# A change to a kernel

A Trainium2 kernel in Tile. Each change is traced through the code before it is run; then its result is given, and at the end why.

## The inputs

From the reference program:

~~~python
D_MODEL = 1024
BATCH = 1
SEQ = 1024
DEPTH = 2
GRID_W = 64
CTX_LEN = 256
EPS = 1e-6
POOL_WINDOWS = (2, 4, 8, 16)
POOL_GROUP = D_MODEL // 16
POOL_WIDTH = len(POOL_WINDOWS) * POOL_GROUP
DIFF_HEAD_DIM = 64
DIFF_V_DIM = 2 * DIFF_HEAD_DIM
DIFF_HEADS = (D_MODEL - POOL_WIDTH) // DIFF_V_DIM
DIFF_WIDTH = DIFF_HEADS * DIFF_V_DIM
QK_WIDTH = DIFF_HEADS * 2 * DIFF_HEAD_DIM
EVEN_IN_WIDTH = POOL_WIDTH + 2 * QK_WIDTH + DIFF_WIDTH
SPLIT_IDX = [POOL_WIDTH, POOL_WIDTH + QK_WIDTH, POOL_WIDTH + 2 * QK_WIDTH]
KV_START = POOL_WIDTH + QK_WIDTH
Q_BLOCK = 128
ROPE_THETA = 10000.0
ROPE_AXIS_PAIRS = DIFF_HEAD_DIM // 4
CHUNK = 128
SG_WIDTH = 2 * D_MODEL
SG_GROUPS = 8
SG_GROUP_DIM = SG_WIDTH // SG_GROUPS
FFN_HIDDEN = 4 * D_MODEL
kernel_name = 'hybrid_pool_diffattn_sgmlp_prefix_dit'
_first_inputs = setup_inputs
_narrow_inputs = setup_inputs
~~~

The reference program's inputs, by name, type and shape:

~~~text
x: float32 [1, 1024, 1024]
c: float32 [1, 1024]
ctx: float32 [1, 256, 1024]
c_ctx: float32 [1024]
ada_w: float32 [2, 1024, 6144]
ada_b: float32 [2, 6144]
norm_mix_g: float32 [2, 1024]
norm_ffn_g: float32 [2, 1024]
ffn_w1: float32 [2, 1024, 4096]
ffn_w2: float32 [2, 4096, 1024]
ev_w_in: float32 [1, 1024, 2560]
ev_w_out: float32 [1, 1024, 1024]
pool_w: float32 [1, 4, 64, 64]
pool_scale: float32 [1, 256]
q_norm_g: float32 [1, 64]
k_norm_g: float32 [1, 64]
lam_q1: float32 [1, 64]
lam_k1: float32 [1, 64]
lam_q2: float32 [1, 64]
lam_k2: float32 [1, 64]
sub_norm_g: float32 [1, 128]
od_w_in: float32 [1, 1024, 4096]
sg_ln_g: float32 [1, 2048]
sg_ln_b: float32 [1, 2048]
sg_w: float32 [1, 8, 128, 128]
sg_b: float32 [1, 8, 128]
od_w_out: float32 [1, 2048, 1024]
~~~

## The kernel

This version passes the check below. Parts that the changes do not touch are left out, as marked.

~~~python
from contextlib import ExitStack, contextmanager
import numpy as np
import concourse.bass as bass
import concourse.tile as tile
from concourse import mybir
from concourse.masks import make_identity
F32 = mybir.dt.float32
F32R = mybir.dt.float32r
AF = mybir.ActivationFunctionType
ALU = mybir.AluOpType
AX = mybir.AxisListType
PSUM = bass.MemoryType.PSUM
DRAM = bass.MemoryType.DRAM
P = 128
D = 1024
SEQ = 1024
CTX = 256
NK = SEQ + CTX
HEADS = 6
FF = 4096
EPS = 1e-6
LAM_INIT = 0.2
NT = SEQ // P
KT = D // P
POOL_WIDTH = 256
QK = 768
SGW = 2048
OPENING = (
    "x0 s0 x1 x2 s1 x3 v1 x4 s2 T1 v2 s3 s4 x5 s5 v3 x6 v4 t2 v5 t3 s6 x7 T4 l0 v0 T5 w0 v6 l1 s7 v7 y0 "
    "T0 q0 a0 b0 a1 l2 T6 w1 r0 x8 g0 s8 a2 b1 t7 m0 b2 l3 g1 a3 g2 r4 l4 m1 h2 b3 h0 x9 a4 g3 w2 r1 m2 "
    "l5 b4 r3 a5 v8 l6 h3 m3 h1 b5 g4 w3 g5 h4 a6 l7 m4 r5 b6 s9 r2 v9 a7 h5 b7 T8 g6 g7 m5 T9 h6 n0 n3 "
    "n1 h7 n2 "
).split()
class Net:
    def __init__(self, tc, ins, out):
# ... lines 36 to 39 left out
        E = mybir.EngineType
# ... lines 41 to 43 left out
    def group(self, fn):
        fn()
        ready = []
        for p in self.pend:
            p[0] -= 1
            if p[0] <= 0:
                ready.append(p)
        self.pend = [p for p in self.pend if p[0] > 0]
        for p in ready:
            p[1]()
    def later(self, fn, delay=1):
        self.pend.append([delay, fn])
    def flush(self):
        while self.pend:
            self.group(lambda: None)
    def name(self, s):
        self.n += 1
        return f"{s}_{self.n}"
    def w_tile(self, shape):
        return self.wpool.tile(shape, F32R, tag="w", name=self.name("w"))
    def stage(self, shape):
        return self.spool.tile(shape, F32, tag="s", name=self.name("s"))
    def xt(self, shape, dt=F32):
        return self.xpool.tile(shape, dt, tag="x", name=self.name("x"))
    def ps(self, shape):
        return self.pspool.tile(shape, F32, tag="mm", bufs=self.n_mm, name=self.name("ps"))
    def tr(self, shape):
        return self.pspool.tile(shape, F32, tag="tr", bufs=self.n_tr, name=self.name("tr"))
    def bank(self, shape, tag):
        return self.bpool.tile(shape, F32, tag=tag, bufs=1, name=self.name(tag))
    def small(self, shape, tag, bufs=4):
        return self.smalls.tile(shape, F32, tag=tag, bufs=bufs, name=self.name(tag))
    def split(self, hi, lo, src):
        nc = self.nc
        nc.scalar.copy(out=hi, in_=src)
        nc.vector.tensor_sub(lo, src, hi.bitcast(F32))
    def split_ps(self, hi, lo, src, parts):
        nc = self.nc
        for h, l, x in parts(hi, lo, src):
            r = self.tr([P, 512]).rearrange("p (a n) -> p a n", a=x.shape[1])
            nc.scalar.copy(out=r.bitcast(F32R), in_=x)
            nc.vector.tensor_sub(l, x, r)
        nc.scalar.copy(out=hi, in_=src)
    def load_split(self, src, shape, scale=None, mk=None):
        nc = self.nc
        mk = mk or self.w_tile
        raw = self.stage(shape)
        nc.sync.dma_start(out=raw, in_=src)
        if scale is not None:
            nc.vector.tensor_mul(raw, raw, scale)
        hi, lo = mk(shape), mk(shape)
        self.split(hi, lo, raw)
        return hi, lo
    def mm3(self, ps, a, b, first, last, more=False):
        nc = self.nc
        (ah, al), (bh, bl) = a, b
        nc.tensor.matmul(ps, ah, bh, start=first, stop=False, skip_group_check=more)
        nc.tensor.matmul(ps, ah, bl, start=False, stop=False, skip_group_check=more)
        nc.tensor.matmul(ps, al, bh, start=False, stop=last, skip_group_check=more)
    def ada_row(self, l, part):
        return self.ad_d[l, 2 * part:2 * part + 2, :].rearrange("(o a) n -> o (a n)", o=1).broadcast_to([P, 1024])
    def row_tile(self, src=None):
        t = self.rpool.tile([P, 1024], F32, tag="row", name=self.name("row"))
        if src is not None:
            self.nc.scalar.dma_start(out=t, in_=src)
        return t
    def rows_mod(self, gain, l, sh, sc):
        a = self.row_tile(self.ada_row(l, sc))
        b = self.row_tile(self.ada_row(l, sh))
        g = self.stage([P, 1024])
# ... lines 114 to 116 left out
    def ada_gen(self, l, g, mk, ahead=False):
        nc = self.nc
        bias = self.stage([P, 512])
# ... lines 120 to 123 left out
        ps = self.tr([P, 512])
        for k in range(KT):
            ts = []
            for hf in range(2):
                t = mk([P, 1024])
                c0 = g * 2048 + hf * 1024
                nc.sync.dma_start(out=t, in_=self.i["ada_w"][l, k * P:(k + 1) * P, c0:c0 + 1024])
                ts.append(t)
            if ahead:
                yield
            for j in range(4):
                nc.tensor.matmul(ps[32 * j:32 * j + 32, :], self.cstat[:, k, :], ts[j // 2][:, (j % 2) * 512:(j % 2) * 512 + 512],
                                 start=(k == 0), stop=(k == KT - 1), tile_position=(0, 32 * j))
            if k < KT - 1 and not ahead:
                yield
# ... lines 139 to 143 left out
        if not ahead:
            yield
    def ada_all(self, items, mk):
        for l, g in items:
            yield from self.ada_gen(l, g, mk, True)
    def ada_tile(self, shape):
        return self.rpool.tile(shape, F32, tag="row", name=self.name("ad"))
    def rstd(self, ss, scale, n=1, tag="rstd"):
        nc = self.nc
        r = self.small([P, n], tag)
# ... lines 154 to 171 stand in the diff
                for k in range(4):
                    nc.tensor.transpose(out=ps[:, k, :], in_=h[:, (g * 4 + k) * P:(g * 4 + k + 1) * P], identity=self.ident)
                dh = H[0][g][:, :, t0:t0 + P]
                dl = H[1][g][:, :, t0:t0 + P]
                nc.scalar.copy(out=dh, in_=ps)
                nc.vector.tensor_sub(dl, ps, dh.bitcast(F32))
        self.later(trans, delay)
    def build(self):
        tc, nc = self.tc, self.nc
        with ExitStack() as es:
            self.es = es
            E = es.enter_context
            pool = lambda name, bufs=1, **kw: E(tc.tile_pool(name=name, bufs=bufs, **kw))
            self.const = pool("const")
            self.mv = self.const.tile([P, NT, 2], F32, name="mv")
            self.lnr = self.const.tile([P, NT], F32, name="lnr")
            self.smalls = pool("smalls", 4)
            self.rpool = pool("rows", 3)
# ... lines 190 to 197 left out
            self.hid_d = self.dram.tile([FF // 256, P, 2, SEQ], F32, name="hid_d")
            self.x_d = self.dram.tile([NT, P, D], F32, name="x_d")
            self.vv_d = self.dram.tile([NT, 4, P, 512], F32, name="vv_d")
# ... lines 201 to 211 left out
            self.h0 = E(tc.tile_pool(name="h0", bufs=1, reuse_waits="tile"))
            H, X = self.phase3()
            H, X = self.ffn(0, H, self.next_l1)
            self.w1_pre = []
            H, X = self.layer1(H)
            self.ffn(1, H, None)
    def new_h(self, c):
        p = self.h0 if c == 0 else self.h1
        return tuple([self.big(p, [P, 4, 512]) for _ in range(2)] for _ in range(2))
    def big(self, pool, shape, dt=F32R):
        return pool.tile(shape, dt, tag="h", bufs=4, name=self.name("h"))
    @staticmethod
    def hk(H, c, k):
        return H[c][0][k // 4][:, k % 4, :], H[c][1][k // 4][:, k % 4, :]
    def phase01(self):
        tc, nc, I = self.tc, self.nc, self.i
        const = self.const
        crow = self.stage([P, P])[0:40]
        nc.sync.dma_start(out=crow[0:8], in_=I["c"].rearrange("o (k p) -> (o k) p", p=P))
        nc.sync.dma_start(out=crow[8:16], in_=I["c_ctx"].rearrange("(k p) -> k p", p=P))
        nc.sync.dma_start(out=crow[16:24], in_=I["norm_mix_g"][0].rearrange("(k p) -> k p", p=P))
        nc.sync.dma_start(out=crow[24:40], in_=I["ada_b"][0, 0:2048].rearrange("(k p) -> k p", p=P))
# ... lines 234 to 238 left out
        ps = self.tr([P, 40])
# ... lines 240 to 246 left out
        with ExitStack() as es:
            hp = es.enter_context(tc.tile_pool(name="p1h", bufs=1))
            H = [(hp.tile([P, KT, 512], F32R, name=f"hh{c}"), hp.tile([P, KT, 512], F32R, name=f"hl{c}")) for c in range(2)]
            XT = {}
            def xhat(src, key, t, n):
                x = self.xt([P, D])
                nc.sync.dma_start(out=x, in_=src[t * P:(t + 1) * P, :])
                def stat():
                    ss = self.small([P, 1], "ss")
                    nc.scalar.activation(sq, x, AF.Square, accum_out=ss)
                    nc.scalar.activation(ss, ss, AF.Sqrt, bias=self.eps, scale=1.0 / D)
                    return ss
                def scale(r):
# ... lines 260 to 264 left out
                def trans(eng=1):
                    o = (t * P) % n
                    for g in range(2):
                        ps = self.bank([P, 4, P], "pv") if g else self.tr([P, 4, P])
                        for k in range(4):
                            nc.tensor.transpose(out=ps[:, k, :], in_=x[:, (g * 4 + k) * P:(g * 4 + k + 1) * P], identity=self.ident)
                        for k2 in range(2):
                            kk = g * 2 + k2 if n == 512 else g
                            dst = XT[key][kk]
# ... lines 274 to 278 left out
                return stat, scale, trans
            for c in range(2):
                XT[c] = [self.wpool.tile([P, 2, 512], F32, tag="w", name=self.name("xT")) for _ in range(4)]
            A = const.tile([P, 2, KT], F32, name="acol")
            B = const.tile([P, 2, KT], F32, name="bcol")
            def hchunk(key, dst, n, off, ks=range(KT)):
                for k in ks:
                    src = XT[key][k // 2][:, k % 2, :] if n == 512 else XT[key][k // 4][:, k % 4, :]
                    nc.gpsimd.tensor_scalar(src, src, A[:, off, k:k + 1], B[:, off, k:k + 1], op0=ALU.mult, op1=ALU.add)
                    self.split(dst[0][:, k, :], dst[1][:, k, :], src)
            tp = self.tok
            er = ExitStack()
            wx = er.enter_context(tc.tile_pool(name="p1w", bufs=5, reuse_waits="tile", side="right"))
            w0, heads = [], []
            aps = self.bank([P, KT, 2, 2], "tr")
            sel = const.tile([P, 2], F32, name="sel")
            nc.vector.tensor_reduce(sel, self.ident.rearrange("p (j r) -> p r j", j=4)[:, 0:2], axis=AX.X, op=ALU.add)
            first = [self.ps([P, 384]) for _ in range(4)]
            with tc.tile_pool(name="ada0", bufs=3, reuse_waits="tile", side="right") as ap:
                ada, xs, rr, rope = {}, [], [], []
                sq = ap.tile([P, D], F32, tag="sq", bufs=1, name="sq")
                def load(k):
                    ada[k] = []
                    for part in range(2):
                        t = ap.tile([P, KT, P], F32, tag="ad", name=self.name("ad")) if part else self.ada_tile([P, KT, P])
                        c0 = part * D + k * P
                        nc.sync.dma_start(out=t, in_=I["ada_w"][0, :, c0:c0 + P].rearrange("(k p) e -> p k e", p=P))
                        ada[k].append(t)
                def cols(k):
# ... lines 308 to 313 left out
                    R = ap.tile([P, 2, P], F32, tag="R", bufs=2, name=self.name("R"))
                    nc.scalar.copy(out=R, in_=ps)
                    ada[k] = R
                def gains(k):
                    R = ada[k]
# ... lines 319 to 322 left out
                def prods(k, tiles=range(4)):
                    hi, lo = w0[k // 2]
# ... lines 325 to 327 left out
                ops = {"x": lambda k: xs.append(xhat(I["x"][0], k // 4, k, 512) if k < NT else xhat(I["ctx"][0], 2, k - NT, CTX)),
# ... lines 329 to 338 left out
            ad = self.ada_all(((0, 1), (0, 2)), self.ada_tile)
            wt = w0
            for h in range(HEADS):
# ... lines 342 to 344 left out
                if h < HEADS - 1:
# ... lines 346 to 349 left out
                    wt = self.head_weights(h + 1, wx, kks=range(1 if h == HEADS - 3 else 3))
# ... lines 351 to 366 left out
    def misc_consts(self):
        nc, I, const = self.nc, self.i, self.const
# ... lines 369 to 372 left out
        ps = self.tr([P, 11])
# ... lines 374 to 385 left out
    def rope_tables(self):
        nc, I = self.nc, self.i
# ... lines 388 to 402 left out
        ops = []
# ... lines 404 to 418 left out
    def head_weights(self, h, wx, wt=None, kks=range(4)):
        nc = self.nc
        wt = [] if wt is None else wt
        in_wx = (range(5), (7,), range(4), (0, 7), range(5), ())[h]
        src = self.i["ev_w_in"][0][:, POOL_WIDTH:].rearrange("(k p) (s e) -> p k s e", p=P, s=3)
        sh = [P, 2, 3 * P]
        for kk in kks:
            raw = self.stage([P, 2, 3, P])
            for k2 in range(2):
                nc.sync.dma_start(out=raw[:, k2], in_=src[:, 2 * kk + k2, :, h * P:(h + 1) * P])
            hi, lo = (wx.tile(sh, F32R, tag="wx", name=self.name("wx")) if i in in_wx else self.w_tile(sh) for i in (2 * kk, 2 * kk + 1))
# ... lines 430 to 432 left out
    def in_head(self, h, H, HC, tp, wt, ad, first):
        nc = self.nc
        def tok(c, i, st):
            t = c * 4 + i
            done = first and c == 0
            ps = first[i] if done else self.ps([P, 384])
            def main():
                for k in range(0 if done else KT):
                    hi, lo = wt[k // 2]
                    self.mm3(ps, (H[c][0][:, k, i * P:(i + 1) * P], H[c][1][:, k, i * P:(i + 1) * P]),
                             (hi[:, k % 2, :], lo[:, k % 2, :]), k == 0, k == KT - 1)
# ... lines 444 to 471 left out
        def ctok(i, st):
            ps = self.ps([P, 256])
            def main():
                for k in range(KT):
                    hi, lo = wt[k // 2]
                    self.mm3(ps, (HC[0][:, k, i * P:(i + 1) * P], HC[1][:, k, i * P:(i + 1) * P]),
                             (hi[:, k % 2, P:], lo[:, k % 2, P:]), k == 0, k == KT - 1)
# ... lines 479 to 513 left out
    def pool_branch(self, H, then):
        nc, I = self.nc, self.i
        W = I["ev_w_in"][0]
        wt = [self.load_split(W[kk * 512:(kk + 1) * 512, 0:POOL_WIDTH].rearrange("(k p) e -> p k e", p=P), [P, 4, 256])
              for kk in range(2)]
        self.merged_raw = {}
        raw = self.stage([P, 2, P])
# ... lines 521 to 527 left out
        PAD = 8
        L = SEQ + 2 * PAD
        mid = slice(PAD, PAD + SEQ)
        for ct in range(2):
# ... lines 532 to 535 left out
            for c in range(2):
                ps = self.ps([P, 512])
                def main():
                    for k in range(KT):
                        hi, lo = wt[k // 4]
                        self.mm3(ps, (hi[:, k % 4, ct * P:(ct + 1) * P], lo[:, k % 4, ct * P:(ct + 1) * P]),
                                 (H[c][0][:, k, :], H[c][1][:, k, :]), k == 0, k == KT - 1)
# ... lines 543 to 605 left out
    def attention(self, ha, hb):
# ... lines 607 to 609 left out
        for s in range(n + 7):
# ... lines 611 to 640 left out
            more = q >= 2 and p in pairs
# ... lines 642 to 664 left out
    def head_load(self, h, hp, hd):
        nc = self.nc
        qs = hp.tile([P, 2, SEQ], F32R, tag="q", name=self.name("q"))
        ks = hp.tile([P, 2, 2, NK], F32R, tag="k", name=self.name("k"))
# ... lines 669 to 732 left out
            pair["ps"] = self.pspool.tile([P, 256], F32, tag="pv", bufs=1, name=self.name("pv"))
        for k in range(k0, k1):
            nc.tensor.matmul(pair["ps"], pair["h"]["v"][:, k * P:(k + 1) * P], pair["pt"][k // 4][:, k % 4, :],
                             start=(k == 0), stop=(k == NK // P - 1))
# ... lines 737 to 739 left out
    def pair_out(self, pair):
        nc, hd, pr, oT = self.nc, pair["h"], pair["pr"], pair["oT"]
        o, ms = hd["o"], hd["ms"]
        ps = self.tr([P, 2, P])
# ... lines 744 to 751 left out
        zz = self.small([P, NT], "zz", 2)
        r = self.small([P, NT], "rr", 2)
        V, A = nc.vector, nc.scalar
        self.tail += [
            lambda: V.tensor_mul(zz, hd["z0"], hd["z0"]),
            lambda: V.tensor_scalar(zz, zz, EPS, 1.0, op0=ALU.mult, op1=ALU.mult),
            lambda: V.scalar_tensor_tensor(out=ms, in0=ms, scalar=1.0 / P, in1=zz, op0=ALU.mult, op1=ALU.add),
            lambda: A.activation(r, ms, AF.Ln),
            lambda: A.activation(r, r, AF.Exp, scale=-0.5),
            lambda: V.tensor_mul(ms, ms, r),
            lambda: V.tensor_mul(ms, ms, r),
            lambda: V.tensor_scalar(ms, ms, -0.5, 1.5, op0=ALU.mult, op1=ALU.add),
            lambda: V.tensor_mul(ms, ms, r),
        ]
        for i in range(4):
            w = slice(i * 2, i * 2 + 2)
            self.tail.append(lambda w=w: V.tensor_mul(o[:, w], o[:, w], ms[:, w].unsqueeze(2).broadcast_to([P, 2, P])))
    def tail_op(self):
        if self.tail:
            self.tail.pop(0)()
    def phase3(self):
        tc, nc, I = self.tc, self.nc, self.i
        H, X, M = [None, None], [], []
        g1b = self.row_tile(self.ada_row(0, 2))
        with tc.tile_pool(name="mgl", bufs=4, reuse_waits="tile") as ml, tc.tile_pool(name="mgh", bufs=12, reuse_waits="tile") as mh:
            for k in range(KT):
                hi, lo = ((mh if k < 6 else ml).tile([P, SEQ], F32R, tag="m", name=self.name("m")) for _ in range(2))
                for c in range(2):
                    s = slice(c * 512, (c + 1) * 512)
                    if k < 2:
                        self.split(hi[:, s], lo[:, s], self.merged_raw[k][:, s])
# ... lines 783 to 787 left out
                    nc.scalar.activation(hi[:, s], ps, AF.Copy, scale=self.gsub)
                    nc.vector.scalar_tensor_tensor(out=lo[:, s], in0=ps, scalar=self.gsub, in1=hi[:, s].bitcast(F32),
                                                   op0=ALU.mult, op1=ALU.subtract)
                M.append((hi, lo))
            for t in range(NT):
                x = self.xt([P, D])
                nc.scalar.dma_start(out=x, in_=I["x"][0, t * P:(t + 1) * P, :])
                X.append(x)
            for n in range(2):
                s = slice(n * 512, (n + 1) * 512)
                wt = []
                for kk in range(4):
                    src = I["ev_w_out"][0, kk * 256:(kk + 1) * 256, s].rearrange("(k p) e -> p k e", p=P)
                    wt.append(self.load_split(src, [P, 2, 512], scale=g1b[:, s].unsqueeze(1).broadcast_to([P, 2, 512])))
                if n == 1:
                    a, b = self.rows_mod(I["norm_ffn_g"][0:1, :], 0, 3, 4)
                    H[0] = self.new_h(0)
                for t in range(NT):
                    ps = self.ps([P, 512])
                    def main():
                        for k in range(KT):
                            hi, lo = wt[k // 2]
                            self.mm3(ps, (M[k][0][:, t * P:(t + 1) * P], M[k][1][:, t * P:(t + 1) * P]),
                                     (hi[:, k % 2, :], lo[:, k % 2, :]), k == 0, k == KT - 1)
                    self.group(main)
                    nc.vector.tensor_add(X[t][:, s], X[t][:, s], ps)
                    if n == 1 and t < 4:
                        self.norm_tile(X, t, a, b, H[0])
                    if n == 1 and t == 4:
                        self.w1_pre = [self.w1_load(0, 0, 0)]
        self.h1 = self.es.enter_context(self.tc.tile_pool(name="h1", bufs=1, reuse_waits="tile"))
        H[1] = self.new_h(1)
        with self.pinned(self.pe_pool[1:]):
            for t in range(4, NT):
                self.norm_tile(X, t, a, b, H[1], delay=(t - 2) // 2)
                if t == 5:
# ... lines 824 to 839 stand in the diff
        T1, T2 = ([self.tp.tile([P, 4, 512], F32R, tag="T", name=self.name("T")) for _ in range(2)] for _ in range(2))
        T3, T4 = [], []
        self.T = (T1, T2, T3, T4)
        G, V = nc.gpsimd, nc.vector
        row = lambda: self.rpool.tile([P, 2, 512], F32, tag="row", name=self.name("T"))
        S = [slice(0, 2), slice(2, 4)]
        B = {}
        for ch in range(2):
            for g in range(2):
                B[ch, g] = row() if ch and g else self.xt([P, 2, 512])
                G.tensor_add(B[ch, g], f32(H[0][0][g], S[ch]), f32(H[0][1][g], S[ch]))
        yield
        for ch in range(2):
            s = S[ch]
            t, t3, t4 = row(), B[ch, 0], B[ch, 1]
            b12, b22 = ([f32(H[1][i][g], s) for i in range(2)] for g in range(2))
            V.tensor_sub(t, b12[0], t3)
            V.tensor_add(t, t, b12[1])
            self.split(T1[0][:, s], T1[1][:, s], t)
            V.tensor_sub(t, b22[0], t)
            V.tensor_add(t, t, b22[1])
            yield
            G.tensor_sub(t3, t, t3)
            G.tensor_sub(t4, t4, t)
            self.split(T2[0][:, s], T2[1][:, s], t)
            yield
            for T, src in ((T3, t3), (T4, t4)):
                T.append([self.xt([P, 2, 512], F32R) for _ in range(2)])
                self.split(T[ch][0], T[ch][1], src)
            yield
    def half(self):
        return self.hp5.tile([P, 512], F32, tag="t5", name=self.name("t5"))
    def sq_relu(self, out, src):
        nc = self.nc
        r = self.half()
        nc.scalar.activation(r, src, AF.Relu)
        nc.vector.scalar_tensor_tensor(out=out, in0=src, scalar=0.0, in1=r, op0=ALU.max, op1=ALU.mult)
    def ffn1(self, l, H):
        nc = self.nc
        ops = self.sums(H)
        next(ops)
        w1 = self.w1_pre
        for f in range(len(w1), 4):
            w1.append(self.w1_load(l, 0, f))
        NP = FF // 256
# ... lines 885 to 890 stand in the diff
                    self.mm3(ps, (w1[f][0][:, k, :], w1[f][1][:, k, :]), self.hk(H, c, k), k == 0, k == KT - 1)
            self.group(main)
            o = self.half()
            self.sq_relu(o, ps)
            nc.sync.dma_start(out=self.hid_d[f // 2, :, f % 2, c * 512:(c + 1) * 512], in_=o)
            if n > 1:
                next(prep, None)
                next(ops, None)
        for g in (prep, ops):
            for _ in g:
                pass
        self.run_pairs(W, 2, NP, H, FfnPair)
    def run_pairs(self, W, first, n, H, cls):
        state = {}
        if first not in self.pw:
            for _ in self.pair_prep(W, first):
                pass
        new = cls(self, first)
        new.load(0)
        new.load(1)
        for i in range(first, n + 1):
            nxt = self.pair_prep(W, i + 1) if i + 1 < n else iter(())
            with self.pinned(self.pin_engines[1:2] if i < n - 4 else ()):
                new = self.pair(i, i < n, i > first, H, state, nxt, new, cls if i + 1 < n else None)
    def pair_prep(self, W, i):
        nc = self.nc
        w = self.pw[i] = {}
        ra, rb = self.stage([P, 4, 256]), self.stage([P, 4, 256])
        for g, raw in enumerate((ra, rb)):
            nc.sync.dma_start(out=raw, in_=W[g * 512:(g + 1) * 512, i * 256:(i + 1) * 256].rearrange("(k p) f -> p k f", p=P))
        a11, a21, a12, a22 = ra[:, :, 0:P], ra[:, :, P:2 * P], rb[:, :, 0:P], rb[:, :, P:2 * P]
        def put(nm, src):
            t = self.w_tile([P, 2, 4, P])
            self.split(t[:, 0], t[:, 1], src)
            w[nm] = t
        G = nc.gpsimd
        put("a11", a11)
        yield
        put("a12", a12)
        yield
        put("a22", a22)
        G.tensor_add(a22, a21, a22)
        yield
        put("s1", a22)
        G.tensor_sub(a21, a11, a21)
        G.tensor_sub(a11, a22, a11)
        yield
        put("s2", a11)
        yield
        G.tensor_sub(a12, a12, a11)
        put("s3", a21)
        yield
        put("s4", a12)
        yield
    def product(self, ps, w, bk, first):
        def main():
            for k in range(4):
                self.mm3(ps, (w[:, 0, k, :], w[:, 1, k, :]), bk(k), first and k == 0, k == 3, not first)
        self.group(main)
    def pair(self, i, cur, old, H, state, nxt, n, cls):
        nc = self.nc
        V = nc.vector
# ... lines 953 to 957 left out
        o = state.pop("o", None)
        new = None
        if cur:
            n.A, n.w = self.ps([P, 512]), w
            state["o"] = n
            self.product(n.A, w["a11"], bk(0, 0), True)
            p1 = self.half()
            nc.scalar.copy(out=p1, in_=n.A)
            next(nxt, None)
        if old:
            self.product(o.A, o.w["a22"], tx(T4), False)
            o.act(1, 0, o.A, True)
        if cur:
            B = self.tr([P, 512])
            self.product(B, w["a12"], bk(0, 1), True)
            V.tensor_add(p1, p1, B)
# ... lines 974 to 976 left out
            next(nxt, None)
        if old:
            self.product(o.C, o.w["s4"], bk(1, 1), False)
            V.tensor_add(o.u, o.u, o.C)
            o.act(0, 1, o.u)
        if cur:
# ... lines 983 to 989 left out
            next(nxt, None)
            if cls:
                new = cls(self, i + 1)
                new.load(0)
# ... lines 994 to 996 left out
            next(nxt, None)
            self.product(n.A, w["s3"], tx(T3), False)
            v = self.half()
            nc.scalar.copy(out=v, in_=n.A)
            V.tensor_add(v, v, n.C)
            n.act(1, 1, v)
            n.mix(0, 1)
            if new:
                new.load(1)
# ... lines 1006 to 1022 stand in the diff
                    nc.sync.dma_start(out=t[:, 2 * g:2 * g + 2], in_=self.hid_d[q + g, :, :, i * 512:(i + 1) * 512])
            else:
                s = slice(j * 512, (j + 1) * 512)
# ... lines 1026 to 1034 stand in the diff
            for t in ts:
# ... lines 1036 to 1047 stand in the diff
            put_a(op, raw[a], (0, 1))
            yield
            put_a(op, raw[a], (2, 3))
            for f in after:
                f()
            yield
        def sub(o, x, y, eng=G):
# ... lines 1055 to 1068 stand in the diff
            yield from put("a11", "b12", [sub("b12", "b22", "b11")], [add("a21", "a21", "a22")])
# ... lines 1070 to 1083 stand in the diff
            for k in range(4):
# ... lines 1085 to 1099 stand in the diff
            for t in range(4):
                if not cont:
                    bank[t] = self.ps([P, 512])
                self.block_mm(bank[t], op, t, not cont)
                if q is None:
                    if b == 0 and p == 0:
                        nc.scalar.copy(out=U[t], in_=bank[t])
# ... lines 1107 to 1202 stand in the diff
        self.pw = {}
        with ExitStack() as es:
            op = lambda name, bufs=1: es.enter_context(tc.tile_pool(name=name, bufs=bufs, reuse_waits="tile"))
            self.tp = op("tt", 4)
            self.hp5 = op("t5", 5)
            with self.pinned(self.pe_pool):
                self.ffn1(l, H)
        with tc.tile_pool(name="hid", bufs=8, reuse_waits="tile") as hp, self.pinned(self.pe_pool):
            ad = self.ada_all(((1, 0), (1, 1), (1, 2)), self.ada_tile) if l == 0 else ()
            es = ExitStack()
            def usum(done=False):
                if done:
                    return es.close()
                up = es.enter_context(tc.tile_pool(name="us", bufs=4, reuse_waits="tile", side="right"))
                return [up.tile([P, 512], F32, tag="u", name=self.name("u")) for _ in range(4)]
            return self.ffn2(self.i["ffn_w2"][l], self.ada_row(l, 5), hp, nxt, self.pre_v, ad, usum)
    def w1_load(self, l, j, f):
        c0 = j * 512 + f * P
        return self.load_split(self.i["ffn_w1"][l, :, c0:c0 + P].rearrange("(k p) f -> p k f", p=P), [P, KT, P])
    def next_l1(self):
        return self.rows_mod(self.i["norm_mix_g"][1:2, :], 1, 0, 1)
    def pre_v(self):
        self.es_wx = ExitStack()
# ... lines 1226 to 1232 stand in the diff
        return self.rows_mod(self.i["norm_ffn_g"][1:2, :], 1, 3, 4)
    def proj_weight(self, W, c0, kk, mk=None):
        return self.load_split(W[kk * 256:(kk + 1) * 256, c0:c0 + 512].rearrange("(k p) e -> p k e", p=P), [P, 2, 512], mk=mk)
    def proj(self, H, wt, t):
        c, o = t // 4, (t % 4) * P
        ps = self.ps([P, 512])
        def main():
            for k in range(KT):
                hi, lo = wt[k // 2]
                hh, hl = self.hk(H, c, k)
                self.mm3(ps, (hh[:, o:o + P], hl[:, o:o + P]), (hi[:, k % 2, :], lo[:, k % 2, :]), k == 0, k == KT - 1)
        self.group(main)
        return ps
    def layer1(self, H):
        tc, nc, I = self.tc, self.nc, self.i
        W = I["od_w_in"][0]
        mv, rs = self.mv, self.lnr
        self.pw = {}
        with ExitStack() as es, self.pinned(self.pe_pool):
            op = lambda name, bufs=1: es.enter_context(tc.tile_pool(name=name, bufs=bufs, reuse_waits="tile"))
            self.hp5 = op("t5", 5)
            bs = op("l1v").tile([P, NT, 4, 6], F32, name="bs")
            es_t = ExitStack()
            for j in range(4):
                if j == 1:
                    self.es_wx.close()
                    self.tp = es_t.enter_context(tc.tile_pool(name="tt", bufs=4, reuse_waits="tile"))
                    ops = self.sums(H)
                wt = self.wv + [self.proj_weight(W, SGW + j * 512, kk) for kk in range(len(self.wv), 4)]
# ... lines 1262 to 1268 stand in the diff
                    nc.vector.bn_stats(out=bs[:, t, j, :], in_=v)
                    nc.scalar.dma_start(out=self.vv_d[t, j], in_=v)
                    if j:
                        next(ops, None)
                    if j == 3:
                        nc.vector.bn_aggr(out=mv[:, t, :], in_=bs[:, t])
            nc.scalar.activation(rs, mv[:, :, 1], AF.Sqrt, bias=self.eps)
            nc.vector.reciprocal(out=rs, in_=rs)
            nc.vector.scalar_tensor_tensor(out=mv[:, :, 0], in0=mv[:, :, 0], scalar=-1.0, in1=rs, op0=ALU.mult, op1=ALU.mult)
            self.run_pairs(W, 0, SGW // 256, H, SgPair)
            es_t.close()
            return self.ffn2(I["od_w_out"][0], self.ada_row(1, 2), op("hid", 8), self.next_f1, self.pre_f1, (),
                             lambda done=False: None if done else [self.half() for _ in range(4)])
    def gate_consts(self):
        nc, I = self.nc, self.i
        ct = self.big(self.h1, [P, 2048], F32)
# ... lines 1285 to 1289 left out
        self.ubuf = self.big(self.h1, [P, 2, 2, 512], F32)
        nc.gpsimd.memset(self.ones, 1.0)
        raw = self.stage([P, 8, P])
        nc.sync.dma_start(out=raw, in_=I["sg_w"][0].rearrange("g m n -> m g n"))
        gb = self.stage([P, P])[0:32]
        for i, nm in enumerate(("sg_ln_g", "sg_ln_b")):
            nc.sync.dma_start(out=gb[16 * i:16 * i + 16], in_=I[nm].rearrange("o (f p) -> (o f) p", p=P))
        def trans():
            for h in range(2):
                ps = self.tr([P, 4, P])
                for g in range(4):
                    nc.tensor.transpose(out=ps[:, g, :], in_=raw[:, h * 4 + g, :], identity=self.ident)
# ... lines 1302 to 1305 left out
        self.later(trans, 4)
class FfnPair:
    def __init__(self, net, i):
        self.net, self.i = net, i
        self.hid = net.big(net.h1, [P, 2, SEQ], F32)
    def mix(self, q, c):
        pass
    def load(self, c):
        pass
    def act(self, q, c, src, psum=False):
        net, nc = self.net, self.net.nc
        out = self.hid[:, q, c * 512:(c + 1) * 512]
# ... lines 1318 to 1321 left out
        if (q, c) == (0, 1):
            nc.sync.dma_start(out=net.hid_d[self.i], in_=self.hid)
class SgPair:
# ... lines 1325 to 1331 left out
    def load(self, c):
        net, nc, i = self.net, self.net.nc, self.i
        v = self.v[c] = net.rpool.tile([P, 4, 256], F32, tag="row", name=net.name("v"))
        nc.sync.dma_start(out=v, in_=net.vv_d[c * 4:c * 4 + 4, i // 2, :, (i % 2) * 256:(i % 2) * 256 + 256].rearrange("t p e -> p t e"))
        for b in range(4):
            t = c * 4 + b
            nc.scalar.activation(v[:, b], v[:, b], AF.Identity, scale=net.lnr[:, t:t + 1], bias=net.mv[:, t, 0:1])
    def bias(self):
        net, nc, i = self.net, self.net.nc, self.i
        ps = net.tr([P, 2, P])
# ... lines 1342 to 1352 left out
        ps = net.tr([P, 4, P])
# ... lines 1354 to 1358 left out
    def act(self, q, c, src, psum=False):
# ... lines 1360 to 1364 left out
        nc.sync.dma_start(out=net.hid_d[self.i, :, q, c * 512:(c + 1) * 512], in_=out)
# ... lines 1366 to 1370 left out
def shape_tables():
# ... lines 1372 to 1377 left out
    tile_it = lambda m: np.ascontiguousarray(m.reshape(NT, P, 64).transpose(1, 0, 2)).astype(np.float32)
    pinv = np.zeros((2, P, SEQ), np.float32)
    for g, w in enumerate((2, 4, 8, 16)):
        lo, hi = np.clip(t - w // 2, 0, SEQ), np.clip(t + w // 2, 0, SEQ)
        pinv[g // 2, (g % 2) * 64:(g % 2) * 64 + 64] = (1.0 / (hi - lo)).astype(np.float32)
    return {"rope_a": tile_it(a), "rope_b": tile_it(b), "pool_inv": pinv}
def kernel(**inputs):
    import concourse.bacc as bacc
    from concourse.bass_utils import run_bass_kernel_spmd
# ... lines 1387 to 1398 left out
~~~

## The check

Each version is built for the chip and then run in the instruction-level simulator with its race detector on. The run must end, and the outputs must be finite and agree with the reference within bounds. A version can fail by a data race, a semaphore race, a deadlock, NaN or inf, wrong values, a read of memory that it has not written, or a refusal by the build. The simulator fills memory that was never written with NaN and refuses most reads of bytes that still belong to an earlier tile. Tile gives a tile its slot at its first write; tiles of one tag take their slots in the order in which the code first writes them, while other ready work may be reordered; a deadlock over slots is found when the kernel is built. The race detector takes semaphore waits and drains, with what follows from them, as order. Queue order serves between TensorE's matmuls and transposes, except in the row-tile case below; on another engine it does not order a compute instruction's write after an earlier compute instruction's read, whatever the distance. It also counts as data races, when nothing orders them, two engines on one PSUM bank and 32-partition quadrant, reads included; two matmuls from different row tiles of one tiling mode into one bank and quadrant; and two Pool instructions in which different Q7 cores both read or both write the same 16 partitions, the cores being counted from each operand's start partition. A wait on an engine's compute instruction covers its earlier compute instructions. Most reads of SBUF or PSUM bytes last written under another tensor's name are refused, padding included.

## Change 1, to the kernel above

~~~diff
--- before.py
+++ after.py
@@ -154,18 +154,19 @@
         nc.scalar.activation(r, ss, AF.Sqrt, bias=self.eps, scale=scale)
         nc.vector.reciprocal(out=r, in_=r)
         return r
-    def norm_tile(self, X, t, a, b, H, delay=2):
-        nc = self.nc
+    def norm_tile(self, X, t, a, b, H, delay=2, edge=None):
+        nc = self.nc
+        edge = t == NT - 1 if edge is None else edge
         xt, t0 = X[t], (t % 4) * P
         nc.scalar.dma_start(out=self.x_d[t], in_=xt)
         ss = self.small([P, 1], "ss")
         h = self.stage([P, 1024])
         nc.scalar.activation(h, xt, AF.Square, accum_out=ss)
         r = self.rstd(ss, 1.0 / D)
-        if t < NT - 1:
+        if not edge:
             h = xt
         nc.vector.scalar_tensor_tensor(out=h, in0=xt, scalar=r, in1=a, op0=ALU.mult, op1=ALU.mult)
-        (nc.gpsimd if t < NT - 1 else nc.vector).tensor_add(h, h, b)
+        (nc.vector if edge else nc.gpsimd).tensor_add(h, h, b)
         def trans():
             for g in range(2):
                 ps = self.tr([P, 4, P])
@@ -824,16 +825,6 @@
                     self.w1_pre.append(self.w1_load(0, 0, 1))
         self.X = X
         return H, X
-    def out_accum(self, X, S, wt, t, ks):
-        nc = self.nc
-        for n in range(2):
-            s = slice(n * 512, (n + 1) * 512)
-            ps = self.ps([P, 512])
-            def main():
-                for k in range(ks):
-                    self.mm3(ps, S(k), (wt[k][0][:, s], wt[k][1][:, s]), k == 0, k == ks - 1)
-            self.group(main)
-            nc.vector.tensor_add(X[t][:, s], X[t][:, s], ps)
     def sums(self, H):
         nc = self.nc
         f32 = lambda t, s=slice(None): t[:, s].bitcast(F32)
@@ -885,6 +876,7 @@
         W = self.i["ffn_w1"][l]
         prep = self.pair_prep(W, 2)
         for n, (c, f) in enumerate(((0, 0), (0, 1), (0, 2), (1, 0), (1, 1), (0, 3), (1, 2), (1, 3))):
+            c = c if l == 0 else 1 - c
             ps = self.ps([P, 512])
             def main():
                 for k in range(KT):
@@ -1006,17 +998,13 @@
             for _ in nxt:
                 pass
         return new
-    def w2_tiles(self, c):
-        hh = [x for g in zip(*self.new_h(c)) for x in g]
-        halves = [x[:, g:g + 2] for x in hh for g in (0, 2)]
-        return lambda shape: halves.pop(0).rearrange("p a n -> p (a n)")
-    def block_prep(self, W, g2b, hp, n):
+    def block_prep(self, W, g2b, hp, n, load_x):
         nc = self.nc
         G = nc.gpsimd
         raw, ahead = {}, {}
         def load(role, f0):
             i, j = int(role[1]) - 1, int(role[2]) - 1
-            t = self.big(self.h1 if role in ("b11", "a11", "b21", "a12") else self.h0, [P, 4, 512], F32)
+            t = self.big(self.h0 if role in ("b11", "a11", "b21", "a12") else self.h1, [P, 4, 512], F32)
             if role[0] == "a":
                 q = f0 // 256 + 2 * j
                 for g in range(2):
@@ -1026,9 +1014,8 @@
                 nc.sync.dma_start(out=t, in_=W[f0 + i * 512:f0 + (i + 1) * 512, s].rearrange("(k p) n -> p k n", p=P))
                 nc.vector.tensor_mul(t, t, g2b[:, s].unsqueeze(1).broadcast_to([P, 4, 512]))
             ahead[role] = t
-        def put_b(op, src, g, mk=None):
-            sh = [P, 2, 512]
-            hi, lo = (mk or self.w_tile)(sh), (mk or self.w_tile)(sh)
+        def put_b(op, src, g):
+            hi, lo = self.w_tile([P, 2, 512]), self.w_tile([P, 2, 512])
             self.split_ps(hi, lo, src[:, 2 * g:2 * g + 2], lambda h, l, x: [(h[:, i:i + 1], l[:, i:i + 1], x[:, i:i + 1]) for i in range(2)])
             op[1].append((hi, lo))
         def put_a(op, src, ts):
@@ -1036,12 +1023,12 @@
                 z = hp.tile([P, 2, 4, P], F32R, tag="hid", name=self.name("hid"))
                 self.split_ps(z[:, 0], z[:, 1], src[:, :, t * P:(t + 1) * P], lambda h, l, x: [(h, l, x)])
                 op[0].append(z)
-        def put(a, b, before=(), after=(), mk=None):
+        def put(a, b, before=(), after=()):
             op = ([], [])
             self.ops.append(op)
-            put_b(op, raw[b], 0, mk)
+            put_b(op, raw[b], 0)
             yield
-            put_b(op, raw[b], 1, mk)
+            put_b(op, raw[b], 1)
             for f in before:
                 f()
             yield
@@ -1055,14 +1042,15 @@
             return lambda: eng.tensor_sub(raw[o], raw[x], raw[y])
         def add(o, x, y, eng=G):
             return lambda: eng.tensor_add(raw[o], raw[x], raw[y])
-        for role in ("b11", "a11", "b21", "a12", "b22", "b12", "a21", "a22"):
-            load(role, 512)
+        for k, role in enumerate(("b11", "a11", "b21", "a12", "b22", "b12", "a21", "a22")):
+            if k in (4, 7):
+                load_x(range(0, 4) if k == 4 else range(4, NT))
+            load(role, 0)
         for b in range(n):
             raw.update(ahead)
-            f0 = 512 + (b + 1) * 1024
+            f0 = (b + 1) * 1024
             more = b + 1 < n
             nx = lambda *roles: [lambda r=r: load(r, f0) for r in roles] if more else []
-            mk = None
             E = G if b else nc.vector
             yield from put("a11", "b11", [sub("b12", "b22", "b12", E)], [sub("a11", "a11", "a21", E)])
             yield from put("a12", "b21", [add("b11", "b11", "b12"), sub("b21", "b21", "b11")])
@@ -1070,14 +1058,7 @@
             yield from put("a22", "b21", nx("b11"), [sub("a22", "a22", "a11")] + nx("a11"))
             yield from put("a22", "b11", nx("b21"), [sub("a12", "a12", "a22")] + nx("b22"))
             yield from put("a21", "b12", nx("b12"), nx("a21"))
-            if not more:
-                halves = []
-                def mk(shape):
-                    if not halves:
-                        z = self.big(self.h1, [P, 4, 512])
-                        halves.extend((z[:, 0:2], z[:, 2:4]))
-                    return halves.pop(0)
-            yield from put("a12", "b22", nx("a22"), nx("a12"), mk=mk)
+            yield from put("a12", "b22", nx("a22"), nx("a12"))
     def block_mm(self, ps, op, t, first):
         a, b = op
         def main():
@@ -1085,15 +1066,10 @@
                 self.mm3(ps, (a[t][:, 0, k, :], a[t][:, 1, k, :]), (b[k // 2][0][:, k % 2, :], b[k // 2][1][:, k % 2, :]),
                          first and k == 0, k == 3, not first)
         self.group(main)
-    def block(self, X, U, b, n, step):
-        nc = self.nc
-        V, G = nc.vector, nc.gpsimd
-        L, R = slice(0, 512), slice(512, 1024)
+    def block(self, X, U, b, n, step, done):
+        nc = self.nc
+        V = nc.vector
         bank = [None] * 4
-        quarter = lambda i, j, t: X[4 * i + t][:, (L, R)[j]]
-        todo = []
-        if b == n - 1:
-            todo = [(q, t) for q in ((0, 1), (1, 0), (1, 1)) for t in range(4)]
         for p, dst in enumerate(((None, 0), ((0, 0), 1), ((1, 1), 0), ((1, 0), 1), (None, 0), ((1, 1), 0), ((0, 1), 1))):
             q, cont = dst
             op = self.ops.pop(0)
@@ -1107,96 +1083,75 @@
                     else:
                         V.tensor_add(U[t], U[t], bank[t])
                 else:
-                    V.tensor_add(quarter(*q, t), quarter(*q, t), bank[t])
+                    z = self.quarter(X, *q, t)
+                    V.tensor_add(z, z, bank[t])
+                if b == n - 1:
+                    done(p, t)
                 step()
-                if p > 4:
-                    for _ in range(2):
-                        if todo:
-                            z, i = todo.pop(0)
-                            G.tensor_add(quarter(*z, i), quarter(*z, i), U[i])
+    @staticmethod
+    def quarter(X, i, j, t):
+        return X[4 * i + t][:, j * 512:(j + 1) * 512]
     def ffn2(self, W, gate, hp, nxt, pre, ad, usum):
-        nc, I = self.nc, self.i
-        NJ = W.shape[0] // 512
+        nc = self.nc
+        V, G = nc.vector, nc.gpsimd
         X = []
         g2b = self.row_tile(gate)
-        for t in range(NT):
-            x = self.xt([P, D])
-            nc.scalar.dma_start(out=x, in_=self.x_d[t])
-            X.append(x)
+        def load_x(ts):
+            for t in ts:
+                x = self.xt([P, D])
+                nc.sync.dma_start(out=x, in_=self.x_d[t])
+                X.append(x)
         self.X = X
         ad = iter(ad)
         NH = [None, None]
-        hid, w2 = {}, []
-        def load_hid(j, c, g):
-            raw = self.stage([P, 2, 512])
-            nc.sync.dma_start(out=raw, in_=self.hid_d[j * 2 + g, :, :, c * 512:(c + 1) * 512])
-            hi, lo = (hp.tile([P, 2, 512], F32R, tag="hid", name=self.name("hid")) for _ in range(2))
-            self.split(hi, lo, raw)
-            hid[c, g] = hi, lo
-        def load_w2(j, k, mk=None):
-            w2.append(self.load_split(W[j * 512 + k * P:j * 512 + (k + 1) * P, :], [P, D], scale=g2b, mk=mk))
-        def accum(t):
-            c, o = t // 4, (t % 4) * P
-            self.out_accum(X, lambda k: tuple(z[:, k % 2, o:o + P] for z in hid[c, k // 2]), w2, t, 4)
-        mk = self.w2_tiles(0)
-        for k in range(4):
-            load_w2(0, k, mk)
-            if k > 1:
-                load_hid(0, 0, k % 2)
-        for g in range(2):
-            load_hid(0, 1, g)
-        n = (NJ - 2) // 2
+        rows = {}
+        n = W.shape[0] // 1024
         self.ops = []
-        prep = self.block_prep(W, g2b, hp, n)
-        for t in range(NT):
-            accum(t)
-            if t > 3:
-                next(prep)
-        hid, w2 = {}, []
-        def final():
-            for k in range(4):
-                load_w2(NJ - 1, k)
-                if k < 2:
-                    load_hid(NJ - 1, 0, k)
-                yield
-            for g in range(2):
-                load_hid(NJ - 1, 1, g)
-                yield
-        fin = final()
+        prep = self.block_prep(W, g2b, hp, n, load_x)
+        for _ in range(4):
+            next(prep)
         cnt = [0]
         def step():
             cnt[0] += 1
-            try:
-                next(prep)
-            except StopIteration:
-                next(fin, None)
+            next(prep, None)
             if cnt[0] % 3 == 0:
                 next(ad, None)
+        def store(t, j):
+            s = slice(j * 512, (j + 1) * 512)
+            nc.sync.dma_start(out=self.out[0, t * P:(t + 1) * P, s], in_=X[t][:, s])
+        def norm(t):
+            c = t // 4
+            if t % 4 == 0:
+                NH[c] = self.new_h(c)
+            self.norm_tile(X, t, *rows["ab"], NH[c], delay=4, edge=t in (3, 4))
+        def done(p, t):
+            if p == 1 and not nxt:
+                store(t, 0)
+            if p == 3 and t == 0:
+                for _ in ad:
+                    pass
+                if nxt:
+                    rows["ab"] = nxt()
+            if p == 4:
+                z = self.quarter(X, 1, 0, t)
+                G.tensor_add(z, z, U[t])
+                if not nxt:
+                    store(4 + t, 0)
+            if p == 5:
+                z = self.quarter(X, 1, 1, t)
+                V.tensor_add(z, z, U[t])
+                z = self.quarter(X, 0, 1, t)
+                G.tensor_add(z, z, U[t])
+                norm(4 + t) if nxt else store(4 + t, 1)
+            if p == 6:
+                if t == 0:
+                    usum(True)
+                    if nxt:
+                        pre()
+                norm(t) if nxt else store(t, 1)
         U = usum()
         for b in range(n):
-            self.block(X, U, b, n, step)
-        for g in (ad, fin):
-            for _ in g:
-                pass
-        usum(True)
-        if nxt:
-            a, b = nxt()
-            pre()
-        for t in range(NT):
-            c = t // 4
-            accum(t)
-            if nxt:
-                if t % 4 == 0:
-                    NH[c] = self.new_h(c)
-                norm = lambda t=t, c=c: self.norm_tile(X, t, a, b, NH[c], delay=min(4, 9 - t))
-                if t == NT - 1:
-                    self.later(norm)
-                else:
-                    norm()
-            else:
-                for n in range(2):
-                    s = slice(n * 512, (n + 1) * 512)
-                    nc.sync.dma_start(out=self.out[0, t * P:(t + 1) * P, s], in_=X[t][:, s])
+            self.block(X, U, b, n, step, done)
         return NH, X
     def ffn(self, l, H, nxt):
         tc = self.tc
@@ -1226,7 +1181,7 @@
         wx = self.es_wx.enter_context(self.tc.tile_pool(name="wx", bufs=2, reuse_waits="tile", side="right"))
         W = self.i["od_w_in"][0]
         mk = lambda s: wx.tile(s, F32R, tag="wx", name=self.name("wx"))
-        self.wv = [self.proj_weight(W, SGW, 0), self.proj_weight(W, SGW, 1, mk)]
+        self.wv = [self.proj_weight(W, SGW, kk, mk if kk == 1 else None) for kk in range(4)]
     def pre_f1(self):
         self.w1_pre = [self.w1_load(1, 0, 0)]
     def next_f1(self):
@@ -1262,7 +1217,7 @@
                 self.wv = []
                 if j == 3:
                     self.gate_consts()
-                for t in range(NT):
+                for t in (4, 5, 6, 7, 0, 1, 2, 3) if j == 0 else range(NT):
                     ps = self.proj(H, wt, t)
                     v = self.half()
                     nc.scalar.activation(v, ps, AF.Gelu)
~~~

### Trace

1. The hunks in order.
 - `norm_tile`: new `edge` argument; chooses `h` (stage tile or `xt`) and the engine of the `b` add.
 - `out_accum` is removed.
 - `ffn1`: `c = c if l == 0 else 1 - c`.
 - `w2_tiles` is removed. `block_prep`: roles b11, a11, b21, a12 move to pool `h0`, the other four to `h1`; `load_x` is called at k = 4 and 7; `f0` starts at 0; `mk` goes.
 - `block`: calls `done(p, t)` in the last block.
 - `ffn2`: the leading and trailing 512-row passes are gone; `done` stores or calls `norm`, with `delay=4`, rows 4-7 first.
 - `pre_v`: four weights loaded instead of two. `layer1`: at j = 0 the order is 4..7, 0..3.

2. `edge`. With `edge=None`, the flag is `t == NT - 1`, so phase3 is unchanged. From `ffn2`, t = 3 and 4 use a stage tile and VectorE; the others overwrite `xt` after `self.x_d[t]` was stored from it. Tile orders that write after the DMA's read. All operands are SBUF fp32, legal for GpSimd and VectorE.

3. Does the K range still cover everything? `n = W.shape[0] // 1024` is 4 for 4096 rows and 2 for 2048. Block b loads from row b*1024; a tiles come from `hid_d[q + g]` with q = f0//256 + 2j, so indices 0..3 for b = 0 and 12..15 for b = 3. All hidden rows are covered once.

4. Slots of tag "h", 4 per pool. h0 receives b11, a11, b21, a12; on reload the order of `nx` is b11, a11, b21, then a12 last. h1 receives b22, b12, a21, a22, reloaded in that same order. Each reload stands after the last read of its role. The first h0 loads need H[0] to be free, and its readers (the pairs) are all traced before. No cycle appears here.

5. Arithmetic of the last block. Products go to U (p0), (0,0), (1,1), (1,0), U (p4), (1,1), (0,1). The final values are: (0,0) after p1; (1,0) + U in done(4); (1,1) + U and (0,1) + U in done(5), after U's last update at p4; (0,1) gets its last product at p6. Each store follows its quarter's last add. `norm(4 + t)` at p5 has quarters (1,0) and (1,1) complete; `norm(t)` at p6 has (0,0) and (0,1). The values hold.

6. Weight preparation. One `put` has four yields, so seven make 28 per block, and a block makes 28 `step` calls. Four calls are made up front, so prep is one operand ahead. At done(5,0) of the last block operand 6 (a12, b22) is not yet prepared; it is prepared by the four steps of p5. `new_h(1)` is called at done(5,0), but its slots are taken at the first write, in `trans`. That is traced later, after b22's reads, so slot order is sound. `usum(True)` at done(6,0) follows the last read of U at done(5,3).

7. When do the transposes get traced? `group` runs `fn()` first, then decrements every pending entry and runs those at 0. `norm` runs in `done`, after that block_mm's group, with delay 4.
 - norm(4), after group (5,0): (5,1), (5,2), (5,3), (6,0); written after (6,0).
 - norm(7), after (5,3): groups (6,0)..(6,3); written after (6,3). H[1] is complete when `ffn2` ends.
 - norm(0), after (6,0): only (6,1), (6,2), (6,3) remain, so its count stands at 1. norm(1), norm(2), norm(3) stand at 2, 3, 4.
 At the return of `ffn2` no column of NH[0] has been written by any traced instruction.

8. First consumer: `layer1` after `ffn(0, ...)`. At j = 0 the groups are t = 4, 5, 6, 7 on H[1]. After the first, norm(0)'s `trans` runs; after the fourth, norm(3)'s. Then t = 0 reads H[0], now complete. `sums(H)` starts at j = 1, after eight groups. The new order closes this case.

9. Second consumer: `ffn(1, H, None)` after layer1's `ffn2`, whose `nxt` is `next_f1`, so `norm` ran there too. `ffn` opens pools and calls `self.ffn1(l, H)`. Its first lines are `ops = self.sums(H)` and `next(ops)`. Up to its first yield `sums` executes `G.tensor_add(B[ch, g], f32(H[0][0][g], S[ch]), f32(H[0][1][g], S[ch]))` for all ch and g. These read all four H[0] tiles, [P, 4, 512] each, hi and lo. Could a group or `flush` stand between? The printed tail of `layer1` returns straight from `ffn2`; `rows_mod` and `w1_load` submit no group in their printed lines; `ffn` has no `flush`. `pinned`'s body is left out; phase3's delayed norms inside a `pinned` block give no sign of flushing. So the pending counts are still 1, 2, 3, 4.

10. Could Tile restore the order? Its dependencies come from the access history: the add is traced before the write, so the later `nc.scalar.copy(out=dh, in_=ps)` becomes a write after a read. The read has no writer under that tile's name, and the h0 slots last held W and hidden operands of the block. The read is therefore of an unwritten tile on every schedule. In the earlier text H[0] was made first, at accum(0)..accum(3), two groups each, and its delay of 4 groups expired well before the end of accum(7); only H[1] was late, and `next(ops)` does not touch H[1].

11. The flip in `ffn1`: at l = 1 the chunk sequence is 1, 1, 1, 0, 0, 1, 0, 0. The three leading groups bring norm(0), norm(1) and norm(2) out. The fourth group reads H[0] over 512 columns in `fn()`, before norm(3)'s `trans` runs at the end of that same group; columns 384..511 are unwritten there. This is a second fault of the same kind.

12. Remaining places. `pre_v` uses more tag "w" tiles, whose earlier holders are released by matmuls that do not depend on them; the count of slots is left out. `next_l1` rows take "row" slots after `ad` is drained at p3 and after g2b's last load. Stores on the sync queue follow the adds by Tile's dependencies. No earlier certain fault appears.

13. Weighing: step 9 is met on every schedule, before step 11, when ffn1 of layer 1 starts its sums. The forecast is a read of H[0] tiles that no instruction has yet written.

Verdict before the run: it reads memory that it has not written, or goes out of bounds (chance of passing: 5 in 100).

### Result

The version read memory that it had not written, or went out of bounds.

~~~text
RuntimeError: Attempt to read data for sbuf tensor h_3134_17139 (id: 2100) accessed memory that's potentially conflicting with
  - h_2928_16140 (line 223, 
~~~

## Trying a fix

Step 9 found it: the refused read of `h_3134` fits `next(ops)` adding unwritten `H[0]` in layer 1's `ffn1`; `h_2928` is likely an earlier block operand in that slot. The message is cut at line 223. The patch also mends step 11's fourth group.

~~~diff
--- before.py
+++ after.py
@@ -869,5 +869,6 @@
         nc = self.nc
         ops = self.sums(H)
-        next(ops)
+        if l == 0:
+            next(ops)
         w1 = self.w1_pre
         for f in range(len(w1), 4):
@@ -883,4 +884,6 @@
                     self.mm3(ps, (w1[f][0][:, k, :], w1[f][1][:, k, :]), self.hk(H, c, k), k == 0, k == KT - 1)
             self.group(main)
+            if l and n == 2:
+                self.flush()
             o = self.half()
             self.sq_relu(o, ps)
~~~

At l = 1 three groups read only H[1]; they release the transposes of rows 0 to 2, and `flush` releases row 3. Only then do `sums` and the fourth group read H[0]. The loop advances `sums` six times, and the existing drain finishes it before `run_pairs`. The risks are row 3's stage tile, held while w1 loads need slots of that tag, and a later fault hidden until now. Both look modest. Chance of passing: 84 in 100.

The patched version passed the check.

The pass confirms that both faults are gone, and that the held stage tile causes no deadlock; the patched version was not run on a chip. It cures: row 3's transposes and the first H[0] adds now stand, in that order, after the third group of layer 1's `ffn1`. In the order of the code no product stands between the flushed transposes and the fourth group. Neither hunk was run alone.

## Why change 1 failed

The deciding rule comes from the code: `group` runs `fn()` first and only then counts down what `later` deferred, so a reader traced before enough groups has no writer before it. Before the change, rows 0 to 3 were normed first and the groups of the later `accum` calls ran out their delay. A chip would be harmed: the add stands before the writing copies in program order, so the sums would use stale bytes.

The trace in hindsight. The forecast was right, by the right cause. Steps 7 and 9 decided it; the counts 1, 2, 3, 4 recompute.

Step 4 is false: "Each reload stands after the last read of its role". The new b11 is loaded during `put("a22", "b21", ...)`, before `put("a22", "b11", ...)` reads the old one, and the new b22 before `put("a12", "b22", ...)`. The slots freed by then are those of b21 and a22. The patched version keeps those lines and passed, so no deadlock follows.

Step 11's second fault, columns 384..511 read by the fourth group, recounts correctly; in the patched version the `flush` after the third group writes row 3 first.

Steps 9 and 12 leaned partly on left-out lines (`pinned`, the "w" slot count). The failing run agrees with step 9's reading that no flush intervenes, and the pass shows no deadlock over the "w" slots.

To carry over. When a change reorders or delays deferred writes, count the group calls left between each `later` and its first reader across function returns, for every caller and layer; the group that holds the reader does not count, because its `fn()` runs before the countdown.
